# A change to a kernel

A Trainium2 kernel in raw Bass for eight cores. Each change is traced through the code before it is run; then its result is given, and at the end why.

## The inputs

From the reference program:

~~~python
D_MODEL = 1024
BATCH = 1
SEQ = 1024
DEPTH = 1
CHUNK = 64
HEAD_DIM = 64
D_MIX = D_MODEL
ROPE_THETA = 10000.0
NORM_EPS = 1e-6
SUBLN_EPS = 1e-5
NEG_INF = -1e30
SWA_WIDTH = D_MIX // 2
SWA_HEADS = SWA_WIDTH // HEAD_DIM
SWA_KV_HEADS = 2
SWA_GROUP = SWA_HEADS // SWA_KV_HEADS
SWA_WINDOW = 128
SWA_WINDOW_CHUNKS = SWA_WINDOW // CHUNK
DIFF_WIDTH = D_MIX - SWA_WIDTH
DIFF_HEADS = DIFF_WIDTH // (2 * HEAD_DIM)
Q_BLOCK = 128
Q_A = SWA_HEADS * HEAD_DIM
K_A = SWA_KV_HEADS * HEAD_DIM
V_A = SWA_KV_HEADS * HEAD_DIM
G_A = SWA_WIDTH
Q_B = DIFF_HEADS * 2 * HEAD_DIM
K_B = DIFF_HEADS * 2 * HEAD_DIM
V_B = DIFF_HEADS * 2 * HEAD_DIM
G_B = DIFF_WIDTH
IN_COLS = [Q_A, K_A, V_A, G_A, Q_B, K_B, V_B, G_B]
SPLITS = [int(v) for v in np.cumsum(IN_COLS)[:-1]]
D_IN = int(sum(IN_COLS))
kernel_name = "hymba_swa_sink_diffattn_gated_trunk"
_drawn_inputs = setup_inputs
def setup_inputs(seed: int = 0) -> dict:
    key = jax.random.key(seed)
    ks = jax.random.split(key, 12)
    f32 = jnp.float32
    x = jax.random.normal(ks[0], (BATCH, SEQ, D_MODEL), f32)
    norm_w = 1.0 + 0.02 * jax.random.normal(ks[1], (DEPTH, D_MODEL), f32)
    w_in = jax.random.normal(ks[2], (DEPTH, D_MODEL, D_IN), f32) * D_MODEL ** -0.5
    sinks = 0.5 * jax.random.normal(ks[3], (DEPTH, SWA_HEADS), f32)
    lambda_q1 = 0.1 * jax.random.normal(ks[4], (DEPTH, HEAD_DIM), f32)
    lambda_k1 = 0.1 * jax.random.normal(ks[5], (DEPTH, HEAD_DIM), f32)
    lambda_q2 = 0.1 * jax.random.normal(ks[6], (DEPTH, HEAD_DIM), f32)
    lambda_k2 = 0.1 * jax.random.normal(ks[7], (DEPTH, HEAD_DIM), f32)
    subln_w = 1.0 + 0.02 * jax.random.normal(ks[8], (DEPTH, 2 * HEAD_DIM), f32)
    w_o = jax.random.normal(ks[9], (DEPTH, D_MIX, D_MODEL), f32) * D_MIX ** -0.5
    final_norm_w = 1.0 + 0.02 * jax.random.normal(ks[10], (D_MODEL,), f32)
    return {"x": x, "norm_w": norm_w, "w_in": w_in, "sinks": sinks,
            "lambda_q1": lambda_q1, "lambda_k1": lambda_k1,
            "lambda_q2": lambda_q2, "lambda_k2": lambda_k2,
            "subln_w": subln_w, "w_o": w_o, "final_norm_w": final_norm_w}
def setup_inputs(seed=0):
    import zlib
    import numpy as np
    out = dict(_drawn_inputs(seed))
    spreads = {}
    factors = {'norm_w': 3.843,
     'sinks': 64.0,
     'lambda_k1': 5.688,
     'lambda_q2': 6.038,
     'subln_w': 25.096,
     'final_norm_w': 8.493}
    for name, (base, spread) in spreads.items():
        noise = np.random.default_rng([zlib.crc32(name.encode()), seed]).standard_normal(out[name].shape)
        drawn = base * np.exp(spread * noise) if base else spread * noise
        out[name] = __import__('jax').numpy.asarray(drawn.astype(out[name].dtype))
    for name, factor in factors.items():
        out[name] = (out[name] * factor).astype(out[name].dtype)
    return out
~~~

## The kernel

This version passes the check below. Parts that the changes do not touch are left out, as marked.

~~~python
from contextlib import ExitStack
import numpy as np
from concourse import mybir
F32 = mybir.dt.float32
F32R = mybir.dt.float32r
ALU = mybir.AluOpType
ACT = mybir.ActivationFunctionType
AX_X = mybir.AxisListType.X
NCORES = 8
P = 128
S = 1024
D = 1024
HD = 64
CHUNK = 64
KD = D // P
NS = S // P
HALF = 512
NB = 4
NG = 4
NKV = 2
NCHUNK = S // CHUNK
SCALE = HD ** -0.5
LAMBDA_INIT = 0.8 - 0.6
NORM_EPS = 1e-6
SUBLN_EPS = 1e-5
NEG = -1e30
FAR = 1e30
FREQS = HD // 2
QA, KA, VA, GA, QB, KB, VB, GB = 0, 512, 640, 768, 1280, 1792, 2304, 2816
A, B = 0, 1
OWN = NS
N_ROWS = NS + 1
NEAR = (3, 7)
PASS = KD // 2
ROPES = [("kb", t) for t in range(6)] + [("qb", 0), ("kb", 6), ("qa", 0), ("kb", 7), ("ka", 0), ("ka", 1)]
ROPE_NO = {r: n for n, r in enumerate(ROPES)}
WHOLE = ("gb",)
def make_plan():
    plan = []
    def splits(*kinds):
        plan.extend(("fetch" if piece[0] in WHOLE else "split", piece) for piece in kinds)
    plan += [("warm",)]
    splits(("kb", 0), ("x", 0), ("kb", 1), ("x", 1), ("kb", 2), ("x", 2), ("kb", 3), ("x", 3))
    plan += [("first", p) for p in range(KD // 2)]
    splits(("x", 4), ("x", 5), ("x", 6), ("x", 7))
    plan += [("square", 0), ("square", 1), ("square", 2), ("rope", ("kb", 0)), ("sum", ("kb", 0))]
    splits(("qb", 0))
    plan += [("rope", ("kb", 1)), ("sum", ("kb", 1))]
    splits(("qb", 1))
    plan += [("keys", 4, 0, KD), ("turn", ("kb", 0)), ("turned", ("kb", 0)), ("rope", ("kb", 2)), ("sum", ("kb", 2)),
             ("keys", 5, 0, KD // 2), ("turn", ("kb", 1)), ("keys", 5, KD // 2, KD)]
    splits(("qb", 2))
    plan += [("square", 3), ("turned", ("kb", 1))]
    splits(("qb", 3))
    plan += [("turn", ("kb", 2)), ("turned", ("kb", 2)), ("rope", ("kb", 3)), ("sum", ("kb", 3)), ("own", "qb", 0, 4)]
    splits(("qa", 0))
    plan += [("square", 4), ("rope", ("kb", 4)), ("sum", ("kb", 4)), ("turn", ("kb", 3)), ("turned", ("kb", 3))]
    splits(("qa", 1))
    plan += [("square", 5), ("keys", 6, 0, KD // 2), ("turn", ("kb", 4)), ("rope", ("kb", 5)), ("turned", ("kb", 4)), ("sum", ("kb", 5))]
    splits(("qa", 2))
    plan += [("square", 7), ("half",)]
    splits(("qa", 3))
    plan += [("keys", 6, KD // 2, KD), ("turn", ("kb", 5)), ("rope", ("qb", 0)), ("turned", ("kb", 5)), ("sum", ("qb", 0)), ("whole",)]
    splits(("ga", 0))
    plan += [("square", 6), ("rope", ("kb", 6)), ("sum", ("kb", 6))]
    splits(("ga", 1))
    plan += [("own", "qa", 0, 3), ("turn", ("qb", 0)), ("own", "qa", 3, 4), ("turned", ("qb", 0)), ("rope", ("qa", 0)),
             ("sum", ("qa", 0)), ("keys", 7, 0, KD // 2), ("turn", ("kb", 6)), ("turned", ("kb", 6)), ("wzero",)]
    splits(("ga", 2))
    plan += [("keys", 7, KD // 2, KD), ("turn", ("qa", 0)), ("rope", ("kb", 7)), ("sum", ("kb", 7))]
    splits(("ga", 3))
    plan += [("own", "ga", 0, 2), ("turn", ("kb", 7)), ("turned", ("qa", 0)), ("turned", ("kb", 7)), ("own", "ga", 2, 3)]
    splits(("kva", 0))
    plan += [("own", "ga", 3, 4)]
    splits(("kva", 1), ("gb", 0), ("gb", 1), ("gb", 2))
    plan += [("lamdot",), ("lamexp",), ("scores", 0), ("max", 0), ("gate", "ga"), ("exp", 0), ("lambda",), ("window", 0), ("norm", 0),
             ("scores", 1), ("weights", 0), ("max", 1), ("parted", 0), ("exp", 1), ("own", "gb", 0, 1), ("norm", 1)]
    splits(("h", 0), ("gb", 3))
    plan += [("scores", 2), ("weights", 1), ("window", 1), ("max", 2), ("parted", 1), ("exp", 2), ("norm", 2), ("rope", ("ka", 0)),
             ("rope", ("ka", 1)), ("scores", 3), ("weights", 2), ("own", "gb", 1, 2), ("max", 3), ("parted", 2), ("exp", 3),
             ("sum", ("ka", 0)), ("sum", ("ka", 1)), ("norm", 3), ("own", "gb", 2, 3), ("turn", ("ka", 0)), ("turn", ("ka", 1)),
             ("turned", ("ka", 0)), ("turned", ("ka", 1)), ("own", "gb", 3, 4), ("weights", 3), ("parted", 3)]
    plan += [("gate", "gb")]
    splits(("h", 1))
    plan += [("wscores", 0)]
    coming = {0: [("h", 2), ("h", 3)], 1: [("h", 4)], 2: [("vb", 0), ("h", 5)], 3: [("vb", 1), ("h", 6)], 4: [("h", 7)],
              5: [("wo", 6), ("vb", 2)], 6: [("wo", 7), ("vb", 3), ("wo", 0), ("wo", 1)], 7: [("wo", k) for k in (2, 3, 4, 5)]}
    windows = {0: [("wscores", 1), ("wsoftmax",), ("wexp", 0), ("wexp", 1)], 1: [("wnorm",), ("wparts",)], 2: [("wturn",)],
               3: [("wvalues",), ("gateturn",), ("wmix",)]}
    for g in range(2 * PASS):
        c, r = divmod(g, PASS)
        plan += [("gather", c, r)]
        if c == 1:
            plan += [("values", r)]
        if r == PASS - 1:
            plan += [("gathered", dt) for dt in range(c * PASS, (c + 1) * PASS)]
        plan += windows.get(g, [])
        splits(*coming[g])
    plan += [("values", dt) for dt in range(PASS, KD - 1)]
    plan += [("values", KD - 1), ("out", 0, 0, 3), ("headsum", 0), ("headsum", 1), ("gated",), ("subnorm", 0), ("subnorm", 1),
             ("out", 1, 0, 3), ("out", 2, 0, 3), ("mixturn", 0), ("out", 3, 0, 3), ("mixturn", 1)]
    plan += [("out", k, c, c + 1) for c in range(3) for k in range(NG, KD)] + [("result",)]
    return plan
PLAN = make_plan()
PIECES = [("rows", st[1]) if st[0] == "square" else st[1] for st in PLAN if st[0] in ("split", "fetch", "square")]
NP_ = len(PIECES)
NUMBER = {piece: n for n, piece in enumerate(PIECES)}
CONSTS_AT = NUMBER["kva", 0]
RAW_SLOTS = 5
EARLY_SLOTS = 8
IN_ROPE = [("x", 5), ("x", 6), ("x", 7)]
EARLY_PIECES = PIECES[:4]
EARLY = [(("kb", 0), 0, HALF), (("x", 0), 0, HALF // 2), (("x", 0), HALF // 2, HALF), (("kb", 0), HALF, D), (("x", 0), HALF, D)]
EARLY += [(piece, half * HALF, (half + 1) * HALF) for half in range(2) for piece in EARLY_PIECES[2:]]
TABLES_AT = len(EARLY_PIECES) + EARLY_SLOTS + len(IN_ROPE) - 1
WHOLE_SLOTS = 3
BEHIND = TABLES_AT + 1 + WHOLE_SLOTS
IN_WHOLE = PIECES[BEHIND - WHOLE_SLOTS:BEHIND]
NO_WAIT = [piece for piece in PIECES[len(EARLY_PIECES):BEHIND] if piece not in IN_ROPE and piece not in IN_WHOLE]
WHOLES = [piece for piece in PIECES if piece[0] in WHOLE]
WHOLE_NO = {piece: n for n, piece in enumerate(WHOLES)}
LATER = [n for n in range(BEHIND, NP_) if PIECES[n] not in WHOLES]
def raw_slot(n):
    return (LATER.index(n) - 1) % RAW_SLOTS
def raw_before(n):
    earlier = [m for m in (*range(len(EARLY_PIECES)), *LATER) if m < n and (m if m < BEHIND else raw_slot(m)) == raw_slot(n)]
    return PIECES[earlier[-1]] if earlier else None
def early_count(piece, column):
    return next(n for n, (p, first, last) in enumerate(EARLY) if p == piece and first <= column < last) + 1
WARM = 9
PARTED_BY_DVE = (0, 1, 2, 3)
OUT_SHARES = ((0, HALF, 4), (HALF, 3 * HALF // 2, 5), (3 * HALF // 2, D, 2))
STORES = ((0, 5 * D // 8), (5 * D // 8, D))
RINGED = ("qb", "qa", "ga", "kva", "h", "vb", "wo")
SCALED = ("x", "vb", "h")
IN_NEAR = [("wo", KD - 2), ("wo", KD - 1)]
RING = [piece for piece in PIECES if piece[0] in RINGED and piece not in IN_NEAR]
RING_NO = {piece: n for n, piece in enumerate(RING)}
FIRST_SLOTS, ALL_SLOTS = 5, 7
POOL_LO = []
KT_SLOTS = 2
def ring_slot(n):
    before = FIRST_SLOTS + KT_SLOTS
    if n < 2 * before:
        return n % before if n % before < FIRST_SLOTS else ALL_SLOTS + n % before - FIRST_SLOTS
    return (n - 2 * before + FIRST_SLOTS) % ALL_SLOTS
def ring_before(n):
    earlier = [m for m in range(n) if ring_slot(m) == ring_slot(n)]
    return earlier[-1] if earlier else None
def build(nc, pieces, norm_w, cos_t, sin_t, mask_t, wmask_t, sinks, lam_t, subln_w, final_w, x_own, out):
    with ExitStack() as ctx:
        def keep(name, shape, dt=F32, stack=ctx):
            return stack.enter_context(nc.sbuf_tensor(name, shape, dt))
# ... lines 154 to 230 left out
        ps = ctx.enter_context(nc.psum_tensor("ps", [P, 8, HALF], F32))
        def sem(name):
            return ctx.enter_context(nc.semaphore(name))
# ... lines 234 to 252 left out
        ring_used = sem("ring_used")
        evac_ok = sem("evac_ok")
        rope_cos_ok = sem("rope_cos_ok")
        rope_sin_ok = sem("rope_sin_ok")
        rope_ok = sem("rope_ok")
        turn_ok = sem("turn_ok")
        turn_hi = sem("turn_hi")
# ... lines 260 to 264 left out
        tanh_ok = sem("tanh_ok")
        silu_ok = sem("silu_ok")
        gate_ok = sem("gate_ok")
        scores_ok = sem("scores_ok")
# ... lines 269 to 318 left out
        SPLIT = [p for p in PIECES if p[0] != "rows" and p not in WHOLES]
# ... lines 320 to 324 left out
        assert sorted(plan_squares) == list(range(NS))
        turns = [st[1] for st in PLAN if st[0] == "turn"]
        turned_lo = [which for which in turns if which[0] in ("qa", "ka")]
        ropes = [st[1] for st in PLAN if st[0] == "rope"]
        assert ropes == ROPES
        def hi_count(piece):
            return plan_splits.index(piece) + 1
        def wait_split(eng, piece):
            if piece in EARLY_PIECES:
                eng.wait_ge(early_lo, early_count(piece, D - 1))
            elif piece in POOL_LO:
                eng.wait_ge(lo_pool, pool_pieces.index(piece) + 1)
            else:
                eng.wait_ge(lo_dve, dve_pieces.index(piece) + 1)
        def rows_count(t):
            return plan_squares.index(t) + 1
        part_used = []
        for st in PLAN:
            if st[0] == "own":
                part_used += [(st[1], p) for p in range(st[2], min(st[3], 3))]
            if st == ("window", 1):
                part_used.append(("kva", 0))
            if st[0] == "out" and st[1] < NG and st[3] == len(OUT_SHARES):
                part_used.append(("wo", st[1]))
        def released(piece):
            kind, p = piece
            if piece in part_used:
                return ring_used, part_used.index(piece) + 1
            if kind == "h":
                c, r = divmod(p, PASS)
                return (ahsum_ok, (c + 1) * PASS) if r == PASS - 1 else (gather_ok, c * (PASS - 1) + r + 1)
            if kind == "vb":
                return values_ok, 2 * p + 2
            return proj_ok, proj_count(("ka", 1) if kind == "kva" else (kind, 0))
        def ring_of(piece):
            slot = ring_slot(RING_NO[piece])
            if slot >= ALL_SLOTS:
                return ring_c[:, slot - ALL_SLOTS]
            return ring_a[:, slot] if slot < FIRST_SLOTS else ring_b[:, slot - FIRST_SLOTS]
        def parts_of(piece):
            kind, p = piece
            if kind == "kb":
                return [wkb[:, part, 2 * p:2 * p + 2, :].rearrange("p k c -> p (k c)") for part in range(2)]
            if kind == "x":
                side, first = slice(p // 4 * P, (p // 4 + 1) * P), 2 * (p % 4)
                return [x_pairs[:, :, part, first:first + 2, side].rearrange("p t k c -> p k t c") for part in range(2)]
            if piece in IN_NEAR:
                first = 4 * IN_NEAR.index(piece)
                return [x_pairs[:, NS // 2 - 1, part, first:first + 4, :].rearrange("p k c -> p (k c)") for part in range(2)]
            return [ring_of(piece)[:, part, :] for part in range(2)]
        def raw_of(piece):
            n = NUMBER[piece]
            if piece in IN_ROPE:
                return (rope_raw, rope_cos, rope_sin)[IN_ROPE.index(piece)][:].rearrange("p r c -> p (r c)")
            if piece in IN_WHOLE:
                return raw_whole[:, IN_WHOLE.index(piece), :]
            return raw_early[:, NO_WAIT.index(piece), :] if n < BEHIND else raw[:, raw_slot(n), :]
        def columns(piece, source, first, last):
            hi, lo = parts_of(piece)
            if piece[0] != "x":
                return source[:, first:last], hi[:, first:last], lo[:, first:last]
            block, tiles = first // HALF, slice(first % HALF // P, (last - 1) % HALF // P + 1)
            return (source[:, first:last].rearrange("p (t c) -> p t c", c=P), hi[:, block, tiles], lo[:, block, tiles])
        def scaled_runs(piece):
            runs = []
            for b in range(2):
                if piece[0] == "h":
                    tile = piece[1] % PASS + b * PASS
                    scale = rstd[:, tile:tile + 1]
                else:
                    k = 2 * (piece[1] % 4) + b
                    scale = nw[:, k:k + 1]
                runs.append((columns(piece, raw_of(piece), b * HALF, (b + 1) * HALF), scale))
            return runs
        def own_rows(part, k):
            return x_pairs[:, NS // 2 - 1, part, k, CHUNK:CHUNK + P]
        KEY_BANK = (0, 1, 2, 3, 5, 7, 1, 3)
        TURN_BANK = {("qb", 0): 6, ("kb", 6): 4, ("kb", 7): 6, ("qa", 0): 4, ("ka", 0): 7, ("ka", 1): 7}
        TURN_BANK.update({("kb", t): (6, 4)[t % 2] for t in range(6)})
        OWN_BANK = {"qb": 0, "qa": 2, "ga": 5, "gb": 6}
        WINDOW_BANK = 7
        GATHER_BANK = (2, 6, 7, 3)
        WSCORE_BANK = (0, 4)
        WTURN_BANK = (4, 5)
        WVALUES_BANK = (4, 5)
        GATE_BANK, O_BANK, MIX_BANK = 1, (0, 1), (6, 7)
        projections = [("kb", t) for t in range(NS // 2)]
        for st in PLAN:
            if st[0] == "keys" and st[3] == KD:
                projections.append(("kb", st[1]))
            if st[0] == "own" and st[3] == 4:
                projections.append((st[1], 0))
            if st[0] == "window":
                projections.append(("ka", st[1]))
        def proj_count(which):
            return projections.index(which) + 1
        def score_banks(h, m):
            first = 2 if m == 1 else 4 * (h % 2)
            return ps[:, first:first + 2, :].rearrange("p b c -> p (b c)")
        def turn_places(which):
            bank = ps[:, TURN_BANK[which], :]
            if which[0] == "kb":
                frames = slice(which[1] * P, (which[1] + 1) * P)
                yield kT[:, :, frames], None, bank.rearrange("p (h s) -> p h s", h=NB)
            elif which[0] == "ka":
                w = which[1]
                yield kaT[:, 0, w, :], kaT[:, 1, w, :], bank[:, w * P:(w + 1) * P]
            elif which[0] == "qb":
                yield q_b[:], None, bank.rearrange("p (h s) -> p h s", h=NB)
            else:
                for m in range(2):
                    rows, cols = slice(m * HD, (m + 1) * HD), slice(m * CHUNK, (m + 1) * CHUNK)
                    for level in range(2):
                        src = bank.rearrange("p (h l s) -> p h l s", h=4, l=2)[rows, :, level, :]
                        yield qabd[rows, 0, level, :, cols], qabd[rows, 1, level, :, cols], src
        def turn_count(which):
            return turns.index(("ka", 1) if which[0] == "ka" else which) + 1
        def pair_out(g):
            return ps[:, O_BANK[g], :].rearrange("p (h m e) -> p h m e", h=2, m=2)
        def wscore(w):
            banks = ps[:, WSCORE_BANK[w]:WSCORE_BANK[w] + 2, :]
            return banks.rearrange("p b (j m s) -> p (b j) m s", j=2, m=2)
        def mix_pair(g):
            return ps[:, MIX_BANK[g], 0:2 * P].rearrange("p (h s) -> p h s", h=2)
        def weights_of(h, part):
            turned = score_banks(h, 0).rearrange("p (t s) -> p t s", s=P)
            yield at_near[:, part, :, h].rearrange("p t l s -> p t (l s)"), turned[:, 0:NS // 2, :]
            yield at_far[:, part, :, h, :], turned[:, NS // 2:, CHUNK:]
        def ah_of(dt):
            return (ahT_even, ahT_odd)[dt % 2][:, dt // 2 % 2]
        def turned_rest(waits, eng, h):
            for i, ((hi, raw_), (lo, _)) in enumerate(zip(weights_of(h, 0), weights_of(h, 1))):
                waits.wait_ge(at_hi, 2 * h + i + 1)
                eng.tensor_tensor(lo, raw_, hi.bitcast(F32), ALU.subtract).then_inc(at_lo, 1)
        TERMS = ((0, 0), (0, 1), (1, 0))
        block = ctx.enter_context(nc.Block())
        @block.sync
        def _(sp):
# ... lines 463 to 482 left out
            for n, (piece, first, last) in enumerate(EARLY):
                cols = slice(first, last)
                sp.dma_start(raw[:, NUMBER[piece], cols], pieces[NUMBER[piece], :, cols]).then_inc(early_in[n], 16)
            for n in range(len(EARLY_PIECES), TABLES_AT):
                load(n)
            for dst, src in ((cos[:], cos_t), (sin[:], sin_t)):
                sp.dma_start(dst, src).then_inc(table_in, 16)
            for n in range(TABLES_AT, CONSTS_AT):
                load(n)
            for dst, src in ((lam_in[:], lam_t.broadcast_to([P, 4, HD])), (sink[:], sinks), (sub_w[:], subln_w.broadcast_to([P, P])),
                             (mask[:], mask_t), (wmask[:], wmask_t.broadcast_to([P, 2, 2]))):
                sp.dma_start(dst, src).then_inc(const_in, 16)
            for n in range(CONSTS_AT, NP_):
                load(n)
            sp.wait_ge(weights_ok, NB)
# ... lines 498 to 504 left out
        def _(pe):
            def own(kind, p0, p1):
                for p in range(p0, p1):
                    if kind in WHOLE:
                        w = WHOLE_NO[(kind, p)]
                        pe.wait_ge(whole_ok, 1)
                        pe.wait_ge(whole_in[w % WHOLE_SLOTS], 16 * (w // WHOLE_SLOTS + 1))
                        for k in (2 * p, 2 * p + 1):
                            mm = pe.matmul(ps[:, OWN_BANK[kind], :], x_whole[:, k, :],
                                           raw_whole[:, w % WHOLE_SLOTS, (k % 2) * HALF:(k % 2 + 1) * HALF],
                                           start=(k == 0), stop=(k == KD - 1))
                        mm.then_inc(proj_ok if p == 3 else ring_used, 1)
                        continue
                    wait_split(pe, (kind, p))
                    hi_lo = parts_of((kind, p))
                    for k in (2 * p, 2 * p + 1):
                        for n, (a, b) in enumerate(TERMS):
                            w = hi_lo[b][:, (k % 2) * HALF:(k % 2 + 1) * HALF]
                            mm = pe.matmul(ps[:, OWN_BANK[kind], :], own_rows(a, k), w,
                                           start=(k == 0 and n == 0), stop=(k == KD - 1 and n == 2))
                    mm.then_inc(proj_ok if p == 3 else ring_used, 1)
            def keys(t, k):
                for n, (a, b) in enumerate(TERMS):
                    mm = pe.matmul(ps[:, KEY_BANK[t], :], x_pairs[:, t % 4, a, k, t // 4 * P:(t // 4 + 1) * P], wkb[:, b, k, :],
                                   start=(k == 0 and n == 0), stop=(k == KD - 1 and n == 2))
                return mm
            pe.wait_ge(const_ok, 1)
            for st in PLAN:
                if st[0] == "warm":
                    for _ in range(WARM):
                        pe.matmul(ps[:, 7, 0:P], ident[:], ident[:], start=True, stop=True)
                if st[0] == "first":
                    p = st[1]
                    for k in (2 * p, 2 * p + 1):
                        for t in range(4):
                            if ("x", p) in EARLY_PIECES:
                                first = (k % 2) * HALF
                                pe.wait_ge(early_lo, max(early_count(("kb", p), first), early_count(("x", p), first + t * P)))
                            elif t == 0 and k % 2 == 0:
                                wait_split(pe, ("kb", p))
                                wait_split(pe, ("x", p))
                            mm = keys(t, k)
                            if k == KD - 1:
                                mm.then_inc(proj_ok, 1)
                if st[0] == "keys":
                    t = st[1]
                    if t > 5:
                        pe.wait_ge(evac_ok, ROPE_NO["kb", {6: 1, 7: 3}[t]] + 1)
                    for k in range(st[2], st[3]):
                        if t == 4 and k % 2 == 0:
                            wait_split(pe, ("x", 4 + k // 2))
                        mm = keys(t, k)
                        if k == KD - 1:
                            mm.then_inc(proj_ok, 1)
                if st[0] == "own":
                    if st[2] == 0:
                        if st[1] == "qb":
                            pe.wait_ge(evac_ok, ROPE_NO["kb", 0] + 1)
                        if st[1] == "qa":
                            pe.wait_ge(evac_ok, ROPE_NO["kb", 2] + 1)
                        if st[1] == "ga":
                            pe.wait_ge(evac_ok, ROPE_NO["kb", 4] + 1)
                        if st[1] == "gb":
                            pe.wait_ge(turn_hi, turns.index(("kb", 7)) + 1)
                    own(*st[1:])
                if st[0] == "window":
                    w = st[1]
                    if w == 0:
                        pe.wait_ge(evac_ok, ROPE_NO["qa", 0] + 1)
                    for k in range(KD):
                        if w == 0 and k % 4 == 0:
                            wait_split(pe, ("kva", k // 4))
                        hi_lo = parts_of(("kva", k // 4))
                        for n, (a, b) in enumerate(TERMS):
                            mm = pe.matmul(ps[:, WINDOW_BANK, w * 2 * P:(w + 1) * 2 * P], x_pairs[:, NS // 2 - 1, a, k, w * P:(w + 1) * P],
                                           hi_lo[b][:, (k % 4) * 2 * P:(k % 4 + 1) * 2 * P],
                                           start=(k == 0 and n == 0), stop=(k == KD - 1 and n == 2))
                        if w == 1 and k == 3:
                            mm.then_inc(ring_used, 1)
                    mm.then_inc(proj_ok, 1)
                if st[0] == "turn":
                    which = st[1]
                    n = turns.index(which)
                    pe.wait_ge(rope_ok, ROPE_NO[which] + 1)
                    bank = TURN_BANK[which]
                    if which in (("kb", 0), ("kb", 1), ("ka", 0)):
                        pass
                    elif which == ("qa", 0):
                        pe.wait_ge(turn_hi, turns.index(("kb", 6)) + 1)
                    elif which == ("ka", 1):
                        pass
                    else:
                        pe.wait_ge(turn_hi, n - 1)
                    if which[0] == "ka":
                        if which[1] == 0:
                            pe.wait_ge(evac_ok, ROPE_NO["ka", 1] + 1)
                        tr = pe.transpose(ps[:, bank, which[1] * P:(which[1] + 1) * P], k_a[:, which[1], :], ident[:])
                    else:
                        src = q_a[:] if which[0] == "qa" else rope_cos[:, ROPE_NO[which] % 2, :]
                        for h in range(4):
                            tr = pe.transpose(ps[:, bank, h * P:(h + 1) * P], src[:, h * P:(h + 1) * P], ident[:])
                    tr.then_inc(turn_ok, 1)
                if st[0] == "scores":
                    h = st[1]
                    if h == 0:
                        pe.wait_ge(turn_hi, turns.index(("kb", 7)) + 1)
                        pe.wait_ge(evac_ok, ROPE_NO["kb", 7] + 1)
                    if h == 1:
                        pe.wait_ge(turn_lo, turned_lo.index(("qa", 0)) + 1)
                        pe.wait_ge(silu_ok, 1)
                    if h >= 1:
                        pe.wait_ge(exp_ok, 2 * h)
                    if h >= 2:
                        pe.wait_ge(at_lo, 2 * (h - 1))
                    for c in range(0, S, HALF):
                        for m in range(2):
                            rows = slice(m * HD, (m + 1) * HD)
                            mm = pe.matmul(score_banks(h, m)[:, c:c + HALF], q_b[rows, h, :], kT[rows, h, c:c + HALF],
                                           start=True, stop=True)
                            if c + HALF == S:
                                mm.then_inc(scores_ok, 1)
                if st[0] == "weights":
                    h = st[1]
                    pe.wait_ge(joined_ok, h + 1)
                    for t in range(NS):
                        keys_t = slice(t * P, (t + 1) * P)
                        tr = pe.transpose(score_banks(h, 0)[:, keys_t], prob[:, h % 2, 0, keys_t], ident[:])
                    tr.then_inc(weights_ok, 1)
                if st[0] == "wscores":
                    w = st[1]
                    if w == 0:
                        pe.wait_ge(turn_hi, len(turns))
                        pe.wait_ge(turn_lo, len(turned_lo))
                    pe.wait_ge(at_lo, 2 * (NB - 1 + w))
                    for j in range(NG):
                        for a, parts in ((0, 2), (1, 1)):
                            mm = pe.matmul(wscore(w)[:, j, 0:parts, :], qabd[:, a, w, j, :], kaT[:, 0:parts, w, :],
                                           start=(a == 0 and j % 2 == 0), stop=(a == 1), skip_group_check=True)
                    mm.then_inc(wscores_ok, 1)
                if st[0] == "gather":
                    c, r = st[1:]
                    piece = ("h", c * PASS + r)
                    wait_split(pe, piece)
                    if (c, r) == (0, 0):
                        pe.wait_ge(at_lo, 2 * NB)
                    hi_lo = parts_of(piece)
                    for dt in range(c * PASS, (c + 1) * PASS):
                        bank = ps[:, GATHER_BANK[dt % PASS], :]
                        if r == 0 and dt == 1:
                            pe.wait_ge(silu_ok, 2)
                        if r == 0 and dt >= PASS:
                            pe.wait_ge(ah_hi, dt - PASS + 1)
                            pe.wait_ge(ah_lo, dt - PASS + 1)
                        for far in range(2):
                            first = far * HALF + dt % PASS * P
                            for n, (a, b) in enumerate(TERMS):
                                if far:
                                    dst = bank.rearrange("p (h l s) -> p h l s", h=NB, l=2)[:, :, B, :]
                                    weights = at_far[:, b, r]
                                else:
                                    dst, weights = bank, at_near[:, b, r].rearrange("p h l s -> p (h l s)")
                                mm = pe.matmul(dst, hi_lo[a][:, first:first + P], weights, start=(r == 0 and far == 0 and n == 0),
                                               stop=(r == PASS - 1 and far == 1 and n == 2))
                        if r == PASS - 1:
# ... lines 669 to 671 left out
                if st[0] == "values":
# ... lines 673 to 677 left out
                    if dt == 0:
                        pe.wait_ge(wmax_ok, 1)
                        pe.wait_ge(gateT_ok, 1)
                    weights = ring_of(("vb", dt // 2))
                    for h in range(NB):
                        first = (dt % 2) * HALF + h * P
                        for a, parts in ((0, 2), (1, 1)):
                            mm = pe.matmul(pair_out(h // 2)[:, h % 2, 0:parts, :], ah_of(dt)[:, a, h * P:(h + 1) * P],
                                           weights[:, 0:parts, first:first + P], start=(dt == 0 and h % 2 == 0 and a == 0),
                                           stop=(dt == KD - 1 and a == 1), skip_group_check=True)
                        if h == 1 and dt == KD - 1:
# ... lines 689 to 734 left out
        def _(act):
            chain = [0]
            def link(ins):
                chain[0] += 1
                ins.then_inc(act_chain, 1)
                act.wait_ge(act_chain, chain[0])
            def copy(out_, in_, scale=1.0):
                return nc.scalar.activation(out_, in_, ACT.Copy, scale=scale)
            def wait_raw(piece):
                n = NUMBER[piece]
                if n < BEHIND:
                    act.wait_ge(raw_early_in[n - len(EARLY_PIECES)], 16)
                else:
                    act.wait_ge(raw_in[raw_slot(n)], 16 * sum(m <= n and raw_slot(m) == raw_slot(n) for m in LATER))
                return raw_of(piece)
            for st in PLAN:
# ... lines 751 to 754 left out
                if st == ("split", EARLY_PIECES[0]):
                    act.wait_ge(norm_in, 16)
                    for n, (piece, first, last) in enumerate(EARLY):
                        act.wait_ge(early_in[n], 16)
                        src, hi, _ = columns(piece, raw[:, NUMBER[piece], :], first, last)
                        k = 2 * piece[1] + first // HALF
                        copy(hi, src, nw[:, k:k + 1] if piece[0] in SCALED else 1.0).then_inc(early_hi, 1)
                if st[0] == "split" and st[1] not in EARLY_PIECES:
# ... lines 763 to 766 left out
                    elif piece[0] in RINGED:
# ... lines 768 to 771 left out
                        if ring_slot(n) >= ALL_SLOTS and before is None:
                            held = NO_WAIT[EARLY_SLOTS // 2:]
                            act.wait_ge(lo_dve, max(dve_pieces.index(q) for q in held if q[0] != "rows") + 1)
                            act.wait_ge(square_ok, max([rows_count(q[1]) for q in held if q[0] == "rows"]))
                        if FIRST_SLOTS <= ring_slot(n) < ALL_SLOTS:
                            act.wait_ge(proj_ok, proj_count(("kb", NS - 1)))
                    if piece[0] in SCALED:
                        if piece == ("h", 0):
                            act.wait_ge(rstd_ok, max(rows_count(t) for t in range(NS)))
                        for (run, hi, _), scale in scaled_runs(piece):
                            ins = copy(hi, run, scale)
# ... lines 783 to 785 left out
                if st[0] == "square":
                    t = st[1]
                    src = wait_raw(("rows", t))
                    nc.scalar.activation(src, src, ACT.Square, accum_out=ss[:, t:t + 1]).then_inc(square_ok, 1)
                if st[0] == "rope":
                    which = st[1]
                    r = ROPE_NO[which]
                    t = which[1] if which[0] == "kb" else OWN if which[0] in ("qb", "qa") else NEAR[which[1]]
                    if t == OWN:
                        act.wait_ge(half_ok, 1)
                    else:
                        act.wait_ge(rstd_ok, rows_count(t))
                    if r == 0:
                        act.wait_ge(proj_ok, NS // 2)
                        act.wait_ge(lo_dve, dve_pieces.index(IN_ROPE[0]) + 1)
                    act.wait_ge(proj_ok, proj_count(("ka", 1) if which[0] == "ka" else which))
                    if r >= 2:
                        act.wait_ge(rope_ok, r - 1)
                    if which[0] == "ka":
                        w = which[1]
                        bank = ps[:, WINDOW_BANK, w * 2 * P:(w + 1) * 2 * P]
                        copy(v_a[:, w, :], bank[:, P:2 * P], rstd[:, t:t + 1])
                        copy(rope_raw[:, r % 2, 0:P], bank[:, 0:P], rstd[:, t:t + 1]).then_inc(evac_ok, 1)
                    else:
                        bank = KEY_BANK[which[1]] if which[0] == "kb" else OWN_BANK[which[0]]
                        copy(rope_raw[:, r % 2, :], ps[:, bank, :], rstd[:, t:t + 1]).then_inc(evac_ok, 1)
                if st[0] == "turned":
                    which = st[1]
                    act.wait_ge(turn_ok, turn_count(which))
                    if which == ("qa", 0):
                        act.wait_ge(wzero_ok, 1)
                    for hi, _, src in turn_places(which):
                        ins = copy(hi, src, -SCALE if which[0] == "qb" else 1.0)
                    ins.then_inc(turn_hi, 1)
                if st[0] == "lamexp":
                    act.wait_ge(lam_dot, 2)
                    nc.scalar.activation(lam_s[:, 2:4], lam_s[:, 0:2], ACT.Exp).then_inc(lam_exp, 1)
                if st[0] == "gate":
                    act.wait_ge(half_ok, 1)
                    act.wait_ge(proj_ok, proj_count((st[1], 0)))
                    dst = gate_a if st[1] == "ga" else gate_b
                    nc.scalar.activation(dst[:], ps[:, OWN_BANK[st[1]], :], ACT.Tanh, scale=half_rstd[:, 0:1]).then_inc(tanh_ok, 1)
                if st[0] == "exp":
                    h = st[1]
                    b = h % 2
                    if h >= 2:
                        act.wait_ge(weights_ok, h - 1)
                    for m in range(2):
                        act.wait_ge(max_ok, 2 * h + m + 1)
                        nc.scalar.activation(prob[:, b, m, :], score_banks(h, m), ACT.Exp, scale=-1.0, bias=low[:, b, m:m + 1],
                                             accum_out=rsum[:, b, m:m + 1]).then_inc(exp_ok, 1)
                if st[0] == "parted":
                    h = st[1]
                    act.wait_ge(weights_ok, h + 1)
# ... lines 840 to 906 left out
        def _(dve):
            chain = [0]
            def link(ins):
                chain[0] += 1
                ins.then_inc(dve_chain, 1)
                dve.wait_ge(dve_chain, chain[0])
            for st in PLAN:
                if st == ("split", EARLY_PIECES[0]):
                    for n, (piece, first, last) in enumerate(EARLY):
                        dve.wait_ge(early_hi, n + 1)
                        k = 2 * piece[1] + first // HALF
                        src, hi, lo = columns(piece, raw[:, NUMBER[piece], :], first, last)
                        if piece[0] in SCALED:
                            ins = nc.vector.scalar_tensor_tensor(out=lo, in0=src, scalar=nw[:, k:k + 1], in1=hi.bitcast(F32),
# ... lines 921 to 924 left out
                if st[0] == "split" and st[1] not in POOL_LO and st[1] not in EARLY_PIECES:
# ... lines 926 to 929 left out
                    if piece[0] in SCALED:
                        if piece == ("h", 0):
                            dve.wait_ge(rstd_ok, max(rows_count(t) for t in range(NS)))
                        for (run, run_hi, run_lo), scale in scaled_runs(piece):
                            ins = nc.vector.scalar_tensor_tensor(out=run_lo, in0=run, scalar=scale,
# ... lines 935 to 937 left out
                    ins.then_inc(lo_dve, 1)
                if st[0] == "rope":
                    which = st[1]
                    r = ROPE_NO[which]
                    t = which[1] if which[0] == "kb" else OWN if which[0] in ("qb", "qa") else NEAR[which[1]]
                    width = P if which[0] == "ka" else HALF
                    pairs = 2 * width // HD
                    if r == 0:
                        dve.wait_ge(table_in, 32)
                        dve.wait_ge(lo_dve, dve_pieces.index(IN_ROPE[-1]) + 1)
                    dve.wait_ge(evac_ok, r + 1)
                    if r >= 2 and ROPES[r - 2][0] in ("qb", "kb"):
                        dve.wait_ge(turn_ok, turns.index(ROPES[r - 2]) + 1)
                    if r >= 2:
# ... lines 952 to 961 left out
                if st[0] == "sum":
                    which = st[1]
                    r = ROPE_NO[which]
                    width = P if which[0] == "ka" else HALF
                    by_cos = rope_cos[:, r % 2, 0:width]
                    dve.wait_ge(rope_cos_ok, r + 1)
                    dve.wait_ge(rope_sin_ok, r + 1)
                    dst = by_cos if which[0] in ("qb", "kb") else q_a[:] if which[0] == "qa" else k_a[:, which[1], :]
                    nc.vector.tensor_tensor(dst, by_cos, rope_sin[:, r % 2, 0:width], ALU.add).then_inc(rope_ok, 1)
                if st[0] == "turned" and st[1] in turned_lo:
                    which = st[1]
                    dve.wait_ge(turn_hi, turn_count(which))
                    for hi, lo, src in turn_places(which):
                        ins = nc.vector.tensor_tensor(lo, src, hi.bitcast(F32), ALU.subtract)
                    ins.then_inc(turn_lo, 1)
                if st[0] == "lamdot":
                    dve.wait_ge(const_in, 16 * 5)
                    for j in range(2):
# ... lines 980 to 982 left out
                    nc.vector.tensor_scalar(neg_sink[:], sink[:], -1.0, None, ALU.mult)
                if st[0] == "lambda":
                    dve.wait_ge(lam_exp, 1)
                    link(nc.vector.tensor_tensor(lam_s[:, 4:5], lam_s[:, 2:3], lam_s[:, 3:4], ALU.subtract))
# ... lines 987 to 993 left out
                if st[0] == "half":
# ... lines 995 to 999 left out
                    nc.vector.tensor_scalar(half_rstd[:], rstd[:, OWN:OWN + 1], 0.5, None, ALU.mult).then_inc(half_ok, 1)
                if st[0] == "gate":
                    g = ("ga", "gb").index(st[1])
                    dst = (gate_a, gate_b)[g]
                    dve.wait_ge(tanh_ok, g + 1)
                    nc.vector.scalar_tensor_tensor(out=dst[:], in0=dst[:], scalar=1.0, in1=ps[:, OWN_BANK[st[1]], :],
                                                   op0=ALU.add, op1=ALU.mult).then_inc(silu_ok, 1)
                if st[0] == "max":
                    h = st[1]
                    b = h % 2
# ... lines 1010 to 1012 left out
                    for m in range(2):
                        dve.wait_ge(scores_ok, 2 * h + m + 1)
                        by_chunk = score_banks(h, m).rearrange("p (c s) -> p c s", s=CHUNK)
                        nc.vector.tensor_tensor_reduce(out=by_chunk, in0=by_chunk, in1=hidden, scale=1.0, scalar=FAR, op0=ALU.add,
                                                       op1=ALU.min, accum_out=low[:, b, m:m + 1]).then_inc(max_ok, 1)
                if st[0] == "norm":
                    h = st[1]
                    b = h % 2
# ... lines 1021 to 1027 left out
                    nc.vector.scalar_tensor_tensor(out=prob[:, b, 0, :], in0=prob[:, b, 1, :], scalar=weight[:, b:b + 1],
                                                   in1=prob[:, b, 0, :], op0=ALU.mult, op1=ALU.add).then_inc(joined_ok, 1)
                if st[0] == "parted" and st[1] in PARTED_BY_DVE:
                    h = st[1]
                    turned_rest(dve, nc.vector, h)
                if st[0] == "wsoftmax":
                    for w in range(2):
                        dve.wait_ge(wsecond_ok, w + 1)
                        for c in range(2):
                            own = slice(c * CHUNK, (c + 1) * CHUNK)
                            ins = nc.vector.scalar_tensor_tensor(out=wprob[:, w, :, own], in0=wscore(w)[:, :, 0, own],
                                                                 scalar=wmask[:, w, c:c + 1], in1=wprob[:, w, :, own],
# ... lines 1040 to 1118 left out
        def _(pool):
            chain = [0]
            def link(ins):
                chain[0] += 1
                ins.then_inc(pool_chain, 1)
                pool.wait_ge(pool_chain, chain[0])
            def inverse_root(root, mean, sums, scale, eps, done):
                link(nc.gpsimd.tensor_scalar(mean, sums, scale, eps, ALU.mult, ALU.add))
                nc.gpsimd.tensor_tensor(root, mean, minus_half[:, 0:root.shape[1]], ALU.pow).then_inc(done, 1)
# ... lines 1128 to 1131 left out
            for st in PLAN:
# ... lines 1133 to 1141 left out
                if st[0] == "gate":
                    g = ("ga", "gb").index(st[1])
                    pool.wait_ge(silu_ok, g + 1)
                    if g == 0:
                        nc.gpsimd.tensor_scalar(gate_a[:], gate_a[:], half_rstd[:, 0:1], None, ALU.mult).then_inc(gate_ok, 1)
# ... lines 1147 to 1174 left out
def rotary_tables():
    inv_freq = (1.0 / (np.float32(10000.0) ** (np.arange(0, HD, 2, dtype=np.float32) / np.float32(HD)))).astype(np.float32)
    freqs = np.arange(S, dtype=np.float32)[:, None] * inv_freq[None, :]
    c, s = (f(freqs.astype(np.float64)).astype(np.float32) for f in (np.cos, np.sin))
    return c, np.stack([-s, s], axis=1)
def chunk_rows(*chunks):
    return np.concatenate([np.arange(c * CHUNK, (c + 1) * CHUNK) for c in chunks])
def own_rows_of(core):
    return chunk_rows(core, NCHUNK - 1 - core)
def key_chunks(core):
    a, b = core, NCHUNK - 1 - core
    before_a = a - 1 if a > 0 else a + 1
    first = [c for c in range(NCHUNK // 2) if c not in (a, before_a)] + [before_a, a]
    rest = [c for c in range(NCHUNK // 2, NCHUNK) if c not in (b - 1, b)]
    return first + rest[:NCHUNK // 2 - 2] + [b, b - 1]
def core_masks(core):
    a, b = core, NCHUNK - 1 - core
    mask = np.zeros((2, CHUNK, NCHUNK), np.float32)
    slots = np.array(key_chunks(core))
    again = (slots < NCHUNK // 2) & (np.arange(NCHUNK) >= NCHUNK // 2)
    mask[A, :, (slots > a) | again] = FAR
    mask[B, :, (slots > b) | again] = FAR
    mask = mask.reshape(P, NCHUNK)
    wmask = np.zeros((1, 2, 2), np.float32)
    if a == 0:
        wmask[0, A, 0] = NEG
    return mask, wmask
# ... lines 1202 to 1210 left out
    def blocks(a):
        return a.transpose(1, 0, 2).reshape(P, D)
# ... lines 1213 to 1227 left out
def kernel(x, norm_w, w_in, sinks, lambda_q1, lambda_k1, lambda_q2, lambda_k2, subln_w, w_o, final_norm_w):
# ... lines 1229 to 1233 left out
    for core in range(NCORES):
        own = own_rows_of(core)
# ... lines 1236 to 1252 left out
    args = [nc.dram_tensor(name, a.shape, F32, kind="ExternalInput").ap() for name, a in maps[0].items()]
    args.append(nc.dram_tensor("out", (P, D), F32, kind="ExternalOutput").ap())
# ... lines 1255 to 1257 left out
    for core in range(NCORES):
# ... lines 1259 to 1261 left out
~~~

## The check

Each version is built for the chip and then run in the instruction-level simulator with its race detector on. The run must end, and the outputs must be finite and agree with the reference within bounds. A version can fail by a data race, a semaphore race, a deadlock, NaN or inf, wrong values, a read of memory that it has not written, or a refusal by the build. The simulator fills memory that was never written with NaN and refuses most reads of bytes that still belong to an earlier tile.

## Change 1, to the kernel above

~~~diff
--- before.py
+++ after.py
@@ -69,15 +69,16 @@
     splits(("ga", 2))
     plan += [("keys", 7, KD // 2, KD), ("turn", ("qa", 0)), ("rope", ("kb", 7)), ("sum", ("kb", 7))]
     splits(("ga", 3))
-    plan += [("own", "ga", 0, 2), ("turn", ("kb", 7)), ("turned", ("qa", 0)), ("turned", ("kb", 7)), ("own", "ga", 2, 3)]
-    splits(("kva", 0))
-    plan += [("own", "ga", 3, 4)]
-    splits(("kva", 1), ("gb", 0), ("gb", 1), ("gb", 2))
-    plan += [("lamdot",), ("lamexp",), ("scores", 0), ("max", 0), ("gate", "ga"), ("exp", 0), ("lambda",), ("window", 0), ("norm", 0),
-             ("scores", 1), ("weights", 0), ("max", 1), ("parted", 0), ("exp", 1), ("own", "gb", 0, 1), ("norm", 1)]
-    splits(("h", 0), ("gb", 3))
-    plan += [("scores", 2), ("weights", 1), ("window", 1), ("max", 2), ("parted", 1), ("exp", 2), ("norm", 2), ("rope", ("ka", 0)),
-             ("rope", ("ka", 1)), ("scores", 3), ("weights", 2), ("own", "gb", 1, 2), ("max", 3), ("parted", 2), ("exp", 3),
+    plan += [("own", "ga", 0, 2), ("turn", ("kb", 7)), ("turned", ("qa", 0)), ("turned", ("kb", 7))]
+    plan += [("lamdot",), ("lamexp",), ("scores", 0), ("max", 0), ("own", "ga", 2, 4)]
+    splits(("kva", 0), ("gb", 0), ("gb", 1), ("gb", 2))
+    plan += [("exp", 0), ("gate", "ga"), ("lambda",), ("own", "gb", 0, 1), ("norm", 0), ("scores", 1), ("weights", 0), ("max", 1),
+             ("parted", 0), ("exp", 1), ("window", 0), ("norm", 1)]
+    splits(("kva", 1))
+    splits(("gb", 3))
+    plan += [("scores", 2), ("weights", 1), ("window", 1), ("max", 2), ("parted", 1), ("exp", 2), ("norm", 2)]
+    splits(("h", 0))
+    plan += [("rope", ("ka", 0)), ("rope", ("ka", 1)), ("scores", 3), ("weights", 2), ("own", "gb", 1, 2), ("max", 3), ("parted", 2), ("exp", 3),
              ("sum", ("ka", 0)), ("sum", ("ka", 1)), ("norm", 3), ("own", "gb", 2, 3), ("turn", ("ka", 0)), ("turn", ("ka", 1)),
              ("turned", ("ka", 0)), ("turned", ("ka", 1)), ("own", "gb", 3, 4), ("weights", 3), ("parted", 3)]
     plan += [("gate", "gb")]
@@ -105,7 +106,7 @@
 PIECES = [("rows", st[1]) if st[0] == "square" else st[1] for st in PLAN if st[0] in ("split", "fetch", "square")]
 NP_ = len(PIECES)
 NUMBER = {piece: n for n, piece in enumerate(PIECES)}
-CONSTS_AT = NUMBER["kva", 0]
+CONSTS_AT = NUMBER["ga", 3]
 RAW_SLOTS = 5
 EARLY_SLOTS = 8
 IN_ROPE = [("x", 5), ("x", 6), ("x", 7)]
@@ -401,7 +402,7 @@
         KEY_BANK = (0, 1, 2, 3, 5, 7, 1, 3)
         TURN_BANK = {("qb", 0): 6, ("kb", 6): 4, ("kb", 7): 6, ("qa", 0): 4, ("ka", 0): 7, ("ka", 1): 7}
         TURN_BANK.update({("kb", t): (6, 4)[t % 2] for t in range(6)})
-        OWN_BANK = {"qb": 0, "qa": 2, "ga": 5, "gb": 6}
+        OWN_BANK = {"qb": 0, "qa": 2, "ga": 7, "gb": 6}
         WINDOW_BANK = 7
         GATHER_BANK = (2, 6, 7, 3)
         WSCORE_BANK = (0, 4)
@@ -563,11 +564,13 @@
                         if st[1] == "qa":
                             pe.wait_ge(evac_ok, ROPE_NO["kb", 2] + 1)
                         if st[1] == "ga":
-                            pe.wait_ge(evac_ok, ROPE_NO["kb", 4] + 1)
+                            pe.wait_ge(evac_ok, ROPE_NO["kb", 5] + 1)
                         if st[1] == "gb":
                             pe.wait_ge(turn_hi, turns.index(("kb", 7)) + 1)
                     own(*st[1:])
                 if st[0] == "window":
+                    if st[1] == 0:
+                        pe.wait_ge(silu_ok, 1)
                     w = st[1]
                     if w == 0:
                         pe.wait_ge(evac_ok, ROPE_NO["qa", 0] + 1)
@@ -611,7 +614,6 @@
                         pe.wait_ge(evac_ok, ROPE_NO["kb", 7] + 1)
                     if h == 1:
                         pe.wait_ge(turn_lo, turned_lo.index(("qa", 0)) + 1)
-                        pe.wait_ge(silu_ok, 1)
                     if h >= 1:
                         pe.wait_ge(exp_ok, 2 * h)
                     if h >= 2:
~~~

### Trace

1. The diff, hunk by hunk.
- Plan: ("own","ga",2,3) and ("own","ga",3,4) merge into ("own","ga",2,4), placed after ("scores",0) and ("max",0). lamdot and lamexp come before the kva0 split. ("exp",0) comes before ("gate","ga"). ("window",0) moves after ("exp",1). The kva1 split moves behind ("norm",1), gb3 ahead of h0, and h0 behind ("norm",2).
- `CONSTS_AT`: five constant DMAs go out before ga3's load instead of kva0's.
- `OWN_BANK["ga"]`: bank 5 becomes 7.
- PE own ga: `evac_ok` wait for kb5 (6) instead of kb4 (5).
- PE window 0: new wait `silu_ok` >= 1.
- PE scores 1: the `silu_ok` wait goes.

2. Who else uses bank 7 before ga? The warm matmuls and `KEY_BANK[5]` = 7. ROPE_NO["kb",5] is 5, so the new wait is `evac_ok` >= 6, incremented by ACT's sixth evacuation copy, the one that reads bank 7. Earlier evacuations run on the same strict-FIFO engine and in `ROPES` order. Turns of kb and qb use banks 6 and 4, scores 0 uses 0 to 3. Nothing else writes bank 7 between ("own","ga",0,2) and ("own","ga",2,4), so no `start` clears ga's written-bits partway. Scores 0 starts in banks 0 to 3 only, and the zero region is one bank by the Trainium skill's PSUM page.

3. Who reads ga in bank 7, and when does the next writer come? ACT's tanh waits `proj_ok` at `proj_count(("ga",0))`; DVE then waits `tanh_ok` >= 1, reads bank 7 and increments `silu_ok`. The next PE writer is window 0, which waits `silu_ok` >= 1. DVE's read is after ACT's, so one wait covers both. Between ga and window 0 PE writes bank 6 (gb 0), banks 4, 5, 2, 3 (scores 1) and 0, 1 (weights 0). No collision on bank 7.

4. Does dropping `silu_ok` at scores 1 uncover something? `score_banks(1, 0)` is banks 4 and 5; `score_banks(1, 1)` is 2 and 3. Bank 5 now has only keys 4, evacuated at count 5, and scores 0 has already waited for `evac_ok` >= ROPE_NO["kb",7]+1 = 10. Bank 4 held the qa turn: `turn_lo` is still waited for, and DVE's subtract follows `turn_hi`, so both readers are done. Banks 2 and 3 wait `exp_ok` >= 2. The removed wait protected only ga in bank 5.

5. Are counts kept? `projections` is built from the plan: before and after the change the tail is kb7, ga, ka0, ka1, gb. `own("ga",2,4)` increments `ring_used` for p=2 and `proj_ok` for p=3; `part_used` takes range(2, min(4,3)) = {2}. Then gb0, kva0 at window 1, gb1, gb2: PE issues them in the same order. Matmuls complete in program order by the skill's TensorE page, so `ring_used` counts mean what `released` says.

6. Ring slots: `RING` excludes gb, so its order is still ga0..3 (8 to 11), kva0 12, kva1 13, h0 14. kva0: 12 % 7 = 5, slot 7, after qa1 (5). kva1: slot 8, after qa2 (6). h0: (14-14+5) % 7 = 5, with no earlier holder and `proj_ok` for kb7. Unchanged. Raw slots: `LATER` ends rows6, ga1, ga2, ga3, kva0, kva1, h0 in both versions; the first 18 pieces do not move, so `BEHIND` and `IN_WHOLE` (qb0, qb1, qb2) stay.

7. Does PE deadlock at window 0? It waits for splits of kva0 and, at k = 4, of kva1, which stands later in the plan. ACT reaches kva1 after exp 1; exp 1 needs max 1, which needs scores 1, issued by PE before window 0. DVE reaches it after max 1, parted 0 and norm 1. Parted 0 needs weights 0, also before window 0 on PE; norm 1 needs exp 1. None needs window 0, so the wait is met.

8. Does the ga gate form a cycle? ACT: lamexp, kva0, exp 0, gate. DVE: lamdot, max 0, kva0, gate, lambda, norm 0, max 1. Exp 0 needs max 0, which needs scores 0; PE issues scores 0 before ga 2 to 4. Scores 0 needs `turn_hi` of kb7, and ACT does that before lamexp. Gate needs ga 2 and 3, split earlier. DVE's kva0 needs ACT's hi, ahead of exp 0. Weights 0 needs norm 0, which does not need it back. The chain runs forward.

9. Does SP block? Order: constants, ga3, kva0, gb0, gb1, gb2, kva1, gb3, h0. kva1's raw slot was rows6's, consumed early. gb3 is whole piece 3, slot 0, needing gb0 consumed: PE runs gb 0 before scores 1 and needs neither gb3 nor h0 for it. h0 then loads after gb3; its split on ACT and DVE stands after norm 2, and PE's first gather is later. The body of `load` is left out, so its exact waits are not tested. No cycle appears.

10. Constants one piece earlier: `const_in` is still 5 x 16 = 80 and lamdot waits for all five. Without this move they would follow ga3 anyway. Whether the constant buffers share bytes with an older tensor sits in the left-out allocation lines; no printed line shows sharing.

11. Bank 6 for gb 0, moved before scores 1: it waits `turn_hi` of kb7, the last turn read in bank 6, and kb turns have no lo reader. Nothing else touches bank 6 until the gb gate, and the gather still waits `silu_ok` 2.

12. Later bank 7: window 1 starts a second group in window 0's bank, at disjoint columns, after window 0 is complete, so its data stays. Rope ka waits for `proj_ok` of ka1, so no ACT read meets those writes. The ka turns wait for `evac_ok` of ka1. At_lo for scores 2 (>= 2) comes from parted 0, ahead of kva1 on DVE.

13. Pool's gate still waits `silu_ok`; its other steps are partly left out. The riskiest new access is window 0's write of bank 7 over ga, closed by the added `silu_ok` wait; next is ga's first write over keys 5, closed by `evac_ok` >= 6. No fault was found; the forecast is a pass, with the unseen load waits and constant buffers as residual risk.

Verdict before the run: it passes the check (chance of passing: 83 in 100).

### Result

The version passed the check.

## Why change 1 passed

A near version failed with a data race:

~~~text
PsumBankConflict: PSUM bank conflict (core 0): DVE READ(ps) and the earlier Activation READ(ps) both use PSUM bank 4, partitions 0-31, and nothing orders them: the earlier instruction is Activation instruction #66 and engine DVE is only synchronized with Activation instructions through #64.
Prior Instruction I-1280 : ACT Activation out=[dt.float32r@qabd_set+512:[[2048, 64], [128, 4], [1, 64]]] in=[dt.float32@ps_set+2112:[[4096, 64], [128, 4], [1, 64]], 0, 1, 0] func=ActivationFunctionType.Copy 
[cut]
~~~

From that version to this one:

~~~diff
--- before.py
+++ after.py
@@ -70,5 +70,5 @@
     plan += [("keys", 7, KD // 2, KD), ("turn", ("qa", 0)), ("rope", ("kb", 7)), ("sum", ("kb", 7))]
     splits(("ga", 3))
-    plan += [("own", "ga", 0, 2), ("turn", ("kb", 7)), ("turned", ("kb", 7)), ("turned", ("qa", 0))]
+    plan += [("own", "ga", 0, 2), ("turn", ("kb", 7)), ("turned", ("qa", 0)), ("turned", ("kb", 7))]
     plan += [("lamdot",), ("lamexp",), ("scores", 0), ("max", 0), ("own", "ga", 2, 4)]
     splits(("kva", 0), ("gb", 0), ("gb", 1), ("gb", 2))
~~~

The easiest break is a count built from one list and raised in the order of another. ACT raises `turn_hi` once per `turned` step, in plan order, but the waiters take their counts from positions in `turns`, built from the `turn` steps. `turns` runs kb0 to kb5, qb0, kb6, qa0, kb7, so `turn_count(("qa", 0))` is 9 and kb7's is 10.

The near version put `("turned", ("kb", 7))` first, so kb7's copy raised `turn_hi` to 9. DVE's qa subtract, `dve.wait_ge(turn_hi, turn_count(which))`, then passed while ACT was still reading bank 4 for `qabd`. The message shows this: Activation instruction #66 writes `qabd_set`, and DVE is synchronized only through #64, likely kb7's copy. By the Trainium skill's PSUM page, two engines reading one bank and quadrant also collide.

In this version the plan line keeps `("turned", ("qa", 0)), ("turned", ("kb", 7))`, the order of the original kernel, so 9 means qa's four copies are done.

The moved ga group is kept safe in bank 7 by `evac_ok` at `ROPE_NO["kb", 5] + 1` = 6 (keys 5 read out) and by window 0's new `silu_ok` wait of 1, which comes after DVE's gate read. That frees bank 5, so scores 1 can lose its `silu_ok` wait.

The trace in hindsight. The forecast was right. Steps 2 to 4 decided it: bank 7 is guarded by `evac_ok` 6 and `silu_ok` 1, and bank 5 has no ga reader left. One detail is false and harmless: step 6 says that `LATER` ends at h0, but it runs on through the other h, vb and wo pieces, in the same order in both versions. Step 4 took "DVE's subtract follows turn_hi" without comparing the order of `turned` steps with `turns`; the near version failed exactly there. Step 5 recounted `proj_ok` and `ring_used` but not `turn_hi`. Steps 9, 10 and 13 rested partly on left-out lines (`load`, the allocations, Pool); the pass settles them for the simulator only, and the chip was not run.

To carry over. When steps of a plan are reordered, compare, for each semaphore, the order in which the engine raises it with the list from which the wait counts are computed; here `turned` steps must keep the order of `turn` steps.
